# A change to a kernel

A Trainium2 kernel in raw Bass. Each change is traced through the code before it is run; then its result is given, and at the end why.

## The inputs

From the reference program:

~~~python
D_MODEL = 1024
BATCH = 1
SEQ = 512
DEPTH = 1
CHUNK = 64
D_MIX = D_MODEL
D_POOL = D_MIX // 2
D_LRU = D_MIX - D_POOL
POOL_WINDOWS = (2, 4, 8, 16)
POOL_GROUPS = len(POOL_WINDOWS)
POOL_GW = D_POOL // POOL_GROUPS
LRU_HEADS = 8
LRU_HD = D_LRU // LRU_HEADS
CONV_W = 4
LRU_C = 8.0
PEER_HEADS = 8
PEER_NKEYS = 128
PEER_N = PEER_NKEYS * PEER_NKEYS
PEER_DKEY = 256
PEER_TOPK = 16
PEER_BLOCK = 128
LN_EPS = 1e-5
ALPHA = (2.0 * DEPTH) ** 0.25
BETA = (8.0 * DEPTH) ** -0.25
kernel_name = "hybrid_pool_rglru_peer_deepnorm_adaln"
_drawn_inputs = setup_inputs
def setup_inputs(seed: int = 0) -> dict:
    key = jax.random.key(seed)
    ks = jax.random.split(key, 32)
    f32 = jnp.float32
    D = D_MODEL
    L = DEPTH
    def nrm(k, shape, s):
        return jax.random.normal(k, shape, f32) * s
    gate_slots = jnp.repeat(jnp.array([0.0, 0.0, 1.0, 0.0, 0.0, 1.0], f32), D)
    a_c = jax.random.uniform(ks[15], (L, D_LRU), f32, 0.9, 0.999)
    a0 = a_c ** (1.0 / LRU_C)
    return {
        "x": nrm(ks[0], (BATCH, SEQ, D), 1.0),
        "c": nrm(ks[1], (BATCH, D), 1.0),
        "ln0_g": 1.0 + nrm(ks[2], (D,), 0.02),
        "ln0_b": nrm(ks[3], (D,), 0.02),
        "ada_w": nrm(ks[4], (L, D, 6 * D), 0.2 * D ** -0.5),
        "ada_b": gate_slots + nrm(ks[5], (L, 6 * D), 0.02),
        "w_in": nrm(ks[6], (L, D, D_POOL + 2 * D_LRU), D ** -0.5),
        "pool_w": nrm(ks[7], (L, POOL_GROUPS, POOL_GW, POOL_GW), POOL_GW ** -0.5),
        "pool_scale": 1.0 + nrm(ks[8], (L, D_POOL), 0.02),
        "conv_w": nrm(ks[9], (L, CONV_W, 1, D_LRU), CONV_W ** -0.5),
        "conv_b": nrm(ks[10], (L, D_LRU), 0.02),
        "lru_wa": nrm(ks[11], (L, LRU_HEADS, LRU_HD, LRU_HD), LRU_HD ** -0.5),
        "lru_ba": nrm(ks[12], (L, LRU_HEADS, LRU_HD), 0.02),
        "lru_wx": nrm(ks[13], (L, LRU_HEADS, LRU_HD, LRU_HD), LRU_HD ** -0.5),
        "lru_bx": nrm(ks[14], (L, LRU_HEADS, LRU_HD), 0.02),
        "lru_lambda": jnp.log(a0) - jnp.log1p(-a0),
        "w_out": nrm(ks[16], (L, D_MIX, D), BETA * D_MIX ** -0.5),
        "ln1_g": 1.0 + nrm(ks[17], (L, D), 0.02),
        "ln1_b": nrm(ks[18], (L, D), 0.02),
        "peer_wq": nrm(ks[19], (L, D, PEER_HEADS * PEER_DKEY), D ** -0.5),
        "peer_k1": nrm(ks[20], (L, PEER_NKEYS, PEER_DKEY // 2), (PEER_DKEY // 2) ** -0.5),
        "peer_k2": nrm(ks[21], (L, PEER_NKEYS, PEER_DKEY // 2), (PEER_DKEY // 2) ** -0.5),
        "peer_u": nrm(ks[22], (L, PEER_N, D), D ** -0.5),
        "peer_v": nrm(ks[23], (L, PEER_N, D), BETA),
        "ln2_g": 1.0 + nrm(ks[24], (L, D), 0.02),
        "ln2_b": nrm(ks[25], (L, D), 0.02),
    }
def setup_inputs(seed=0):
    import zlib
    import numpy as np
    out = dict(_drawn_inputs(seed))
    spreads = {}
    factors = {'lru_ba': 19.445, 'lru_bx': 5.725, 'ln2_g': 8.167, 'ln2_b': 8.021, 'pool_scale': 2.791}
    for name, (base, spread) in spreads.items():
        noise = np.random.default_rng([zlib.crc32(name.encode()), seed]).standard_normal(out[name].shape)
        drawn = base * np.exp(spread * noise) if base else spread * noise
        out[name] = __import__('jax').numpy.asarray(drawn.astype(out[name].dtype))
    for name, factor in factors.items():
        out[name] = (out[name] * factor).astype(out[name].dtype)
    return out
~~~

## The kernel

This version passes the check below. Parts that the changes do not touch are left out, as marked.

~~~python
from contextlib import ExitStack
import concourse.bass as bass
from concourse import mybir
from concourse.alu_op_type import AluOpType as ALU
F32 = mybir.dt.float32
F32R = mybir.dt.float32r
F16 = mybir.dt.float16
U32 = mybir.dt.uint32
ACT = mybir.ActivationFunctionType
AX = mybir.AxisListType
P = 128
D = 1024
KD = D // P
S = 512
TB = S // P
NMOD = 6
WINDOWS = (2, 4, 8, 16)
NG = len(WINDOWS)
CONV_W = 4
H = 8
DK = 256
NK = 128
K = 16
PICKS = H * K
CHUNK_C = 512
PIECES = ([("ada", j) for j in range(4)] + [("win", 1), ("ada", 4), ("ada", 5), ("win", 0), ("ada", 6), ("ada", 7)]
          + [("win", 2), ("ada", 8), ("ada", 9), ("wout", 0), ("wout", 1), ("ada", 10)]
          + [("wq", 0), ("ada", 11), ("wq", 1), ("wq", 2), ("wq", 3)])
GATE_PIECES = (4, 5, 10, 11)
SLOTS = 4
SLOT_OF = [n % SLOTS for n in range(len(PIECES) - 5)] + [0, 3, 1, 2, 3]
CAND_A = 4 * K
CAND = CAND_A + (K - 4) * 4
LN_EPS = 1e-5
ALPHA = 2.0 ** 0.25
LRU_C = 8.0
DROPPED = -3.0e38
PAD_P = max(WINDOWS)
PAD_C = 4
NT = NK
GT = 2
RT = 2 * GT
OUTS = 2 * TB
TOK = 8
STAGE_T = 64
NST = S // STAGE_T
T_TURN, T_RANK, T_SCATTER, T_STORE = 22, 24, 4 * TB, 8
T_EARLY = T_RANK + T_SCATTER + T_STORE
GATE_UP = 2.0 ** 15
COLS = {}
# ... lines 51 to 56 left out
NCOLS = _n
ROWS = ("ln0_g", "ln0_b", "ln1_g", "ln1_b", "ln2_g", "ln2_b", "gate1_b", "gate2_b")
FIN_POOL = 2
Y_BANKS = 6
BANKS_RANK = (7, 1)
BANKS_SCATTER = (7, 6)
AT_SCORES = (6, 12)
AT_EXP = 20
C_ID, C_IOTA, C_ONE, C_MEAN, C_EPS, C_CNT = 0, P, 2 * P, 3 * P, 3 * P + 1, 3 * P + 2
NCONST = C_CNT + NG * PAD_P
class Chain:
    def __init__(self, eng, sem, reg=None, per=0):
        self.eng, self.sem, self.reg, self.per, self.n = eng, sem, reg, per, 0
    def link(self, ins):
        ins.then_inc(self.sem, 1)
        self.n += 1
        self.eng.wait_ge(self.sem, self.n if self.reg is None else self.reg * self.per + self.n)
def build(nc, x, cols, rows, consts, ada_w, w_in, w_out, wq, pool_w, wa, wx, k1t, k2t, ut, v, out):
    ctx = ExitStack()
    with ctx:
        def sb(name, shape, dt=F32):
            return ctx.enter_context(nc.sbuf_tensor(name, shape, dt))
        def sem(name):
            return ctx.enter_context(nc.semaphore(name))
        gates = nc.dram_tensor("gates_dram", [NT // 2, P, NST, 2 * STAGE_T], F32, kind="Internal").ap()
        early = nc.dram_tensor("early_dram", [T_EARLY, P, S], F32, kind="Internal").ap()
        bank = [ctx.enter_context(nc.psum_tensor(f"bank{i}", [P, 512], F32)) for i in range(8)]
# ... lines 84 to 97 left out
        hsum = sb("hsum", [P, H, KD])
        hmean = sb("hmean", [P, H, KD])
        before = ExitStack()
        ARENA = 23552
        hT = before.enter_context(nc.sbuf_tensor("hT", [P, KD, S], F32))
        wbuf = before.enter_context(nc.sbuf_tensor("wbuf", [P, SLOTS * KD * CHUNK_C], F32))
        arena = before.enter_context(nc.sbuf_tensor("arena", [P, ARENA], F32))
        before.close()
        h_hi = sb("h_hi", [P, KD, S], F32R)
# ... lines 107 to 124 left out
        def vec(name, j=None):
            a, b = COLS[name]
            return col[:, a:b] if j is None else col[:, a + j:a + j + 1]
        silu_c = sc[:, 0:8]
        scale1, bias1, scale2, bias2 = (sc[:, 8 * n:8 * n + 8] for n in (1, 2, 3, 4))
# ... lines 130 to 132 left out
        h2T = wbuf[:, 3 * KD * CHUNK_C:].rearrange("p (k n) -> p k n", k=KD)
        piece_buf = wbuf[:, :].rearrange("p (s k n) -> p s k n", s=SLOTS, k=KD)
# ... lines 135 to 187 left out
                "decay_ready", "a_ready", "tanh_ready", "b_square_ready", "b_root_ready", "gated_x_ready",
                "gelu_ready", "lru_ready", "mod_part_ready", "gate_bias_landed", "gate_rows_ready", "y_summed", "y_read",
                "residual_scaled", "residual_ready"))
        (s_hmean, s_centre, s_qmm, s_qev, s_smm, s_sev, s_routed, s_eq, s_eqmul, s_e1e2, s_qsd,
         s_shift, s_exp, s_wt, s_hot, s_scmm, s_scev) = (
            sem(n) for n in (
                "head_mean_ready", "wq_centred", "q_summed", "q_ready", "scores_summed", "scores_ready",
                "scores_ranked", "match_ready", "match_times_index", "experts_ready",
                "q_sd_ready", "values_shifted", "exp_ready", "weights_ready",
                "onehots_ready", "scatter_bank_full", "scatter_bank_read"))
        s_hhi, s_hlo, s_uhi, s_ulo, s_vhi, s_vlo, s_whi, s_wlo, s_keyof = (
            sem(n) for n in ("h_hi_ready", "h_lo_ready", "u_hi_ready", "u_lo_ready", "v_hi_ready", "v_lo_ready",
                             "weighted_hi_ready", "weighted_lo_ready", "key_table_ready"))
# ... lines 201 to 208 left out
        s_cv, s_cl, s_cs, s_cf, s_ff = (sem(n) for n in ("vector_step", "route_step", "softmax_step",
                                                   "final_step", "final_stats"))
        src = {"ada": ada_w, "win": w_in, "wout": w_out, "wq": wq}
        at_piece = {p: n for n, p in enumerate(PIECES)}
        ada_order = [j for name, j in PIECES if name == "ada"]
        win_order = [j for name, j in PIECES if name == "win"]
        def piece(name, j):
            return piece_buf[:, SLOT_OF[at_piece[(name, j)]]]
        def wait_piece(eng, name, j):
            n = at_piece[(name, j)]
            eng.wait_ge(s_piece[SLOT_OF[n]], 16 * SLOT_OF[:n + 1].count(SLOT_OF[n]))
        def used_up(n):
            name, j = PIECES[n]
            if name == "ada":
                return s_part, ada_order.index(j) + 1
            if name == "win":
                return s_zmm, 4 * (win_order.index(j) + 1)
            if name == "wout":
                return s_ymm, 2 * TB
            return s_centre, 2 * (j + 1)
        def query_weights(h, half):
            at = (h % 2) * DK + half * P
            return piece("wq", h // 2)[:, :, at:at + P]
        def both_of(tables, at):
            return tables[:, :, bass.ds(at, TOK)].unsqueeze(2).to_broadcast([P, 2, P, TOK])
        def of(table, at):
            return table[:, bass.ds(at, TOK)].unsqueeze(1).to_broadcast([P, P, TOK])
# ... lines 236 to 247 left out
            def load_u(i, c):
                tile = i * RT + (c + RT)
                sp.wait_ge(s_ulo, i * RT + (c + 1))
                sp.dma_start(u_raw[:, c % RT:c % RT + 1], ut[bass.ds(tile, 1)]
                             .rearrange("a p k n -> p a k n")).then_inc(s_u[c % RT], 16)
            def store_early(i, c):
                tile = i * RT + c
                sp.wait_ge(s_act, i * RT + (c + 1))
                sp.dma_start(early[bass.ds(tile, 1)].rearrange("a p n -> p a n"),
                             gelu_out[:, c % GT:c % GT + 1, :]).then_inc(s_spill[c % GT], 16)
# ... lines 258 to 320 left out
        def _(pool):
            def load_rows(g, b):
                for row, name in ((row_g, g), (row_b, b)):
                    r = ROWS.index(name)
                    pool.dma_start(row[:, :], rows[r:r + 1, :].to_broadcast([P, D])).then_inc(s_rows, 16)
            def load_gate_bias(name):
                r = ROWS.index(name)
                pool.dma_start(row_gate[:, :], rows[r:r + 1, :].to_broadcast([P, D])).then_inc(s_gatein, 16)
# ... lines 329 to 335 left out
            pool.dma_start(pw, pool_w.rearrange("g i j -> i g j")).then_inc(s_gatew, 16)
            def affine(nth, n):
                if n == 0:
                    pool.wait_ge(s_tr, KD * (nth + 1))
                    pool.wait_ge(s_rows, 32 * (nth + 1))
                tb = n % TB
                if n < TB:
                    pool.tensor_tensor(xt[:, tb, :], xt[:, tb, :], row_g[:, :], ALU.mult).then_inc(s_x0mul, 1)
                else:
                    pool.wait_ge(s_x0mul, TB * nth + tb + 1)
                    pool.tensor_tensor(xt[:, tb, :], xt[:, tb, :], row_b[:, :], ALU.add).then_inc(s_x0, 1)
            pool.wait_ge(s_piece[3], 16)
            load_rows("ln0_g", "ln0_b")
# ... lines 349 to 353 left out
            pool.wait_ge(s_sig, 8)
            for c in range(4):
                pool.tensor_tensor(gi[:, c, :], gi[:, c, :], xc[:, c, :], ALU.mult).then_inc(s_ix, 1)
            pool.wait_ge(s_ymm, 2 * TB)
            pool.wait_ge(s_yres, 2 * TB)
            load_gate_bias("gate2_b")
            def centre(h):
                pool.wait_ge(s_hmean, h + 1)
                w = piece("wq", h // 2)[:, :, (h % 2) * DK:(h % 2 + 1) * DK]
                pool.tensor_tensor(w, w, hmean[:, h, :].unsqueeze(2).to_broadcast([P, KD, DK]), ALU.add
                                   ).then_inc(s_centre, 1)
            def lo_wq(h):
                for half in range(2):
                    pool.wait_ge(s_qhi, 2 * h + half + 1)
                    pool.tensor_tensor(u_lo[:, half], query_weights(h, half), u_hi[:, half].bitcast(F32), ALU.subtract
                                       ).then_inc(s_qlo, 1)
            pool.dma_start(keys[:, 0, :], k1t).then_inc(s_keys, 16)
            pool.dma_start(keys[:, 1, :], k2t).then_inc(s_keys, 16)
            for a in range(4):
                centre(a)
                lo_wq(a)
            for h, ahead in enumerate(((), (4, 5), (6, 7), ())):
                for a in ahead:
                    centre(a)
                    lo_wq(a)
                pool.wait_ge(s_eq, h + 1)
                eb = eq_b.rearrange("p (t j) a -> p t j a", t=TB)
                pool.tensor_tensor(eb, eb, s_posf[:, 1].unsqueeze(2).to_broadcast([P, TB, K, K]),
                                   ALU.mult).then_inc(s_eqmul, 1)
            def split_u(i, c):
                pool.wait_ge(s_uhi, i * RT + (c + 1))
                pool.tensor_tensor(u_lo[:, c % GT], u_raw[:, c % RT], u_hi[:, c % GT].bitcast(F32), ALU.subtract
                                   ).then_inc(s_ulo, 1)
            def split_v(s, n):
                pool.wait_ge(s_vhi, n + 1)
                pool.tensor_tensor(v_lo[:, s, :], v_raw[:, s, :], v_hi[:, s, :].bitcast(F32), ALU.subtract
                                   ).then_inc(s_vlo, 1)
# ... lines 391 to 422 left out
            for tb in range(FIN_POOL):
                pool.wait_ge(s_fnorm, tb + 1)
                pool.tensor_tensor(xt[:, tb, :], xt[:, tb, :], row_g[:, :], ALU.mult).then_inc(s_fing, 1)
                pool.wait_ge(s_fing, tb + 1)
                pool.tensor_tensor(xt[:, tb, :], xt[:, tb, :], row_b[:, :], ALU.add).then_inc(s_fin[tb], 1)
        @block.scalar
        def _(act):
# ... lines 430 to 434 left out
            act.wait_ge(s_absl, 1)
            act.activation(t4[2], t4[0], ACT.Exp, scale=-1.0).then_inc(s_expl, 1)
            def root_of_variance(nth):
                for tb in range(TB):
                    act.wait_ge(s_aggr, TB * nth + tb + 1)
                    act.activation(sd[:, tb:tb + 1], mv[:, tb, 1:2], ACT.Sqrt, bias=eps).then_inc(s_sd, 1)
            def modulate(nth, banks, scale, bias):
                act.wait_ge(s_sc, nth + 1)
                for k in range(KD):
                    made = bank[banks[k % len(banks)]][:, :]
                    act.wait_ge(s_tr, KD * nth + k + 1)
                    if nth:
                        act.activation(h_hi[:, k, :], made, ACT.Identity, bias=bias[:, k:k + 1],
                                       scale=scale[:, k:k + 1]).then_inc(s_hhi, 1)
                    act.activation((hT, h2T)[nth][:, k, :], made, ACT.Identity, bias=bias[:, k:k + 1],
                                   scale=scale[:, k:k + 1]).then_inc(s_h, 1)
            root_of_variance(0)
            modulate(0, (2, 3, 4, 5), scale1, bias1)
            act.wait_ge(s_zero, 4)
            for n in range(12):
                dst = (zx[:, n % 4, PAD_C:], zp[:, n % 4, PAD_P:], zg[:, n % 4, :])[n // 4]
                act.wait_ge(s_zmm, n + 1)
                act.activation(dst, bank[n % 2][:, :], ACT.Copy).then_inc(s_zev, 1)
            act.wait_ge(s_zev, 12)
            for c in range(4):
                act.activation(zg[:, c, :], zg[:, c, :], ACT.Gelu_apprx_tanh).then_inc(s_gelu, 1)
            for n in range(8):
                c, dst, bias = n // 2, (gr, gi)[n % 2], ("lru_ba", "lru_bx")[n % 2]
                act.wait_ge(s_gmm, n + 1)
                act.activation(dst[:, c, :], bank[4 + n % 2][:, :], ACT.Sigmoid, bias=vec(bias, c)).then_inc(s_sig, 1)
            for g in range(NG):
                act.wait_ge(s_poolmm, g + 1)
# ... lines 467 to 470 left out
            for c in range(4):
                act.activation(pa[:, c, PAD_P:], gr[:, c, :], ACT.Exp, scale=decay[:, c:c + 1]).then_inc(s_a, 1)
            act.wait_ge(s_a, 4)
            for c in range(4):
                act.activation(gr[:, c, :], gr[:, c, :], ACT.Tanh, scale=ndecay[:, c:c + 1]).then_inc(s_th, 1)
            for c in range(4):
                act.wait_ge(s_bsq, c + 1)
                act.activation(pb[:, c, PAD_P:], pb[:, c, PAD_P:], ACT.Sqrt).then_inc(s_sqrt, 1)
            root_of_variance(1)
            act.wait_ge(s_part, len(ada_order))
            modulate(1, (4, 5), scale2, bias2)
            def hi_wq(h, half):
                act.wait_ge(s_centre, h + 1)
                if h:
                    act.wait_ge(s_qmm, 2 * h + half - 1)
                act.activation(u_hi[:, half], query_weights(h, half), ACT.Copy).then_inc(s_qhi, 1)
            def queries(i, par, h, first):
                if not first:
                    act.wait_ge(s_smm, h - 1)
                for half in range(2):
                    act.wait_ge(s_qmm, h * 2 + (half + 1))
                    act.activation(qT[:, par, half, :], bank[half][:, :], ACT.Copy)
                    act.activation(sq[:, par, half, :], bank[half][:, :], ACT.Square).then_inc(s_qev, 1)
                    if h + 1 < H:
                        hi_wq(h + 1, half)
            def scores(par, h, first):
                act.wait_ge(s_smm, h + 1)
                if not first:
                    act.wait_ge(s_routed, h - 1)
                for b in range(2):
                    act.activation(s_all[:, par, 2 * b:2 * b + 2, :],
                                   bank[(2, 5)[par] + b][:, :].rearrange("p (t n) -> p t n", t=2), ACT.Copy
                                   ).then_inc(s_sev, 1)
            def hi_u(i, c):
                act.wait_ge(s_u[c % RT], i * 16 + 16 * (c // RT + 1))
                if c >= GT or not isinstance(i, int):
                    act.wait_ge(s_amm, i * RT + (c - (GT - 1)))
                act.activation(u_hi[:, c % GT], u_raw[:, c % RT], ACT.Copy).then_inc(s_uhi, 1)
            def early_gelu(i, c, banks):
                act.wait_ge(s_amm, i * RT + (c + 1))
                if c >= GT or not isinstance(i, int):
                    act.wait_ge(s_spill[c % GT], i * 32 + 16 * (c // GT))
                act.activation(gelu_out[:, c % GT, :], bank[banks[c % GT]][:, :], ACT.Gelu_apprx_tanh
                               ).then_inc(s_act, 1)
                hi_u(i, c + GT)
            def rank_tiles(a, b):
                for n in range(a, b):
                    early_gelu(0, n, BANKS_RANK)
            act.wait_ge(s_ymm, 2 * TB)
            hi_wq(0, 0)
            hi_wq(0, 1)
            queries(0, 0, 0, True)
            queries(0, 1, 1, True)
            scores(0, 0, True)
# ... lines 525 to 534 left out
            scores(1, H - 1, False)
            act.activation(pk[:, 0, :], bank[4][:, 0:TB * H], ACT.Sqrt, bias=eps).then_inc(s_qsd, 1)
            rank_tiles(AT_SCORES[1], AT_EXP)
            act.wait_ge(s_shift, 1)
            act.activation(vs, wt, ACT.Exp).then_inc(s_exp, 1)
            rank_tiles(AT_EXP, T_TURN)
            for n, (dst, scale) in enumerate(((i1T, 1.0), (i2T, 1.0), (wT[:, 0:S // 2], GATE_UP), (wT[:, S // 2:], GATE_UP))):
                act.wait_ge(s_scmm, n + 1)
                src_at = slice(0, S) if n < 2 else slice((n - 2) * S // 2, (n - 1) * S // 2)
                act.activation(dst, bank[n][:, src_at], ACT.Copy, scale=scale).then_inc(s_scev, 1)
            for n in range(T_TURN, T_RANK):
                early_gelu(0, n, BANKS_SCATTER)
# ... lines 547 to 558 left out
            def hi_v(s, landed, free):
                act.wait_ge(s_v[s], landed)
                if free is not None:
                    act.wait_ge(s_vmm, free)
                act.activation(v_hi[:, s, :], v_raw[:, s, :], ACT.Copy).then_inc(s_vhi, 1)
# ... lines 564 to 569 left out
            def gelu(i, c, first):
                act.wait_ge(s_amm, i * RT + (c + 1))
                if first:
                    act.wait_ge(s_spill[c % GT], 16 * T_EARLY // GT)
                else:
                    act.wait_ge(s_w, i * RT + (c - (GT - 1)))
                act.activation(gelu_out[:, c % GT, :], bank[c % RT][:, :], ACT.Gelu_apprx_tanh).then_inc(s_act, 1)
# ... lines 577 to 600 left out
            for tb in range(TB):
                act.wait_ge(s_ff, tb + 1)
                act.activation(sd[:, tb:tb + 1], mv[:, tb, 1:2], ACT.Sqrt, bias=eps).then_inc(s_fsd, 1)
                act.wait_ge(s_frs, tb + 1)
                act.activation(xt[:, tb, :], xt[:, tb, :], ACT.Identity, bias=nmean[:, tb:tb + 1],
                               scale=rstd[:, tb:tb + 1]).then_inc(s_fnorm, 1)
        @block.tensor
        def _(pe):
            def modulation(j):
                n = ada_order.index(j)
                pe.wait_ge(s_part, n + 1)
                if j in GATE_PIECES:
                    mm = pe.matmul(bank[(6, 3)[j % 2]][:, :], ones, part[:, n % 2, :], start=True, stop=True)
                else:
                    for m in range(4):
                        mm = pe.matmul(bank[7][:, 4 * j + m:4 * j + m + 1], part[:, n % 2, m * P:(m + 1) * P],
                                       ones[:, 0:1], start=True, stop=True)
                mm.then_inc(s_modmm, 1)
            def transposes(nth, banks, chunks=range(KD)):
                pe.wait_ge(s_ln, TB * (nth + 1))
                for k in chunks:
                    if k >= len(banks):
                        pe.wait_ge(s_h, KD * nth + k - len(banks) + 1)
                    for tb in range(TB):
                        mm = pe.transpose(bank[banks[k % len(banks)]][:, tb * P:(tb + 1) * P],
                                          xt[:, tb, k * P:(k + 1) * P], ident)
                    mm.then_inc(s_tr, 1)
            pe.wait_ge(s_cst, 16)
            transposes(0, (2, 3, 4, 5), range(4))
            for j in range(4):
                modulation(j)
            transposes(0, (2, 3, 4, 5), range(4, KD))
            pe.wait_ge(s_h, KD)
            for n in range(12):
                wait_piece(pe, "win", win_order[n // 4])
# ... lines 636 to 664 left out
            def mixer_output(n, chunks):
                for k in chunks:
                    mm = pe.matmul(bank[n % Y_BANKS][:, :], yT[:, k, (n // 2) * P:(n // 2 + 1) * P],
                                   piece("wout", n % 2)[:, k, :], start=(k == 0), stop=(k == KD - 1))
                return mm
# ... lines 670 to 672 left out
            for n in range(2 * TB):
                if n >= Y_BANKS:
                    pe.wait_ge(s_yres, n - Y_BANKS + 1)
                mixer_output(n, range(NG if n < Y_BANKS else 0, KD)).then_inc(s_ymm, 1)
            transposes(1, (4, 5))
            pe.wait_ge(s_yres, 2 * TB)
            modulation(10)
            modulation(11)
            def thrice(out, k, n, pairs):
                (a_hi, a_lo), (b_hi, b_lo) = pairs
                pe.matmul(out, a_hi, b_hi, start=(k == 0), stop=False)
                pe.matmul(out, a_hi, b_lo, start=False, stop=False)
                return pe.matmul(out, a_lo, b_hi, start=False, stop=(k == n - 1))
            def queries(par, h, first):
                for half in range(2):
                    pe.wait_ge(s_qlo, 2 * h + half + 1)
                    if not first:
                        pe.wait_ge(s_qev, h * 2 + (half - 1))
                    for k in range(KD):
                        if first:
                            pe.wait_ge(s_hlo, k + 1)
                        mm = thrice(bank[half][:, :], k, KD, ((u_hi[:, half, k, :], u_lo[:, half, k, :]),
                                                              (h_hi[:, k, :], h_lo[:, k, :])))
                    mm.then_inc(s_qmm, 1)
            def scores(par, h, first, var_at):
                pe.wait_ge(s_qev, h * 2 + 2)
                if not first:
                    pe.wait_ge(s_sev, h * 2 - 2)
                for tb in range(TB):
                    for half in range(2):
                        at = (tb % 2) * DK + half * NK
                        pe.matmul(bank[(2, 5)[par] + tb // 2][:, at:at + NK],
                                  qT[:, par, half, tb * P:(tb + 1) * P], keys[:, half, :], start=True, stop=True)
                for tb in range(TB):
                    for half in range(2):
                        mm = pe.matmul(bank[4][:, var_at(tb)], sq[:, par, half, tb * P:(tb + 1) * P], mean_col,
                                       start=(half == 0), stop=(half == 1))
                mm.then_inc(s_smm, 1)
            def static_at(h):
                return lambda tb: slice(h * TB + tb, h * TB + tb + 1)
            def register_at(h):
                return lambda tb: bass.ds(h * TB + tb, 1)
            pe.wait_ge(s_h, 2 * KD)
            pe.wait_ge(s_yres, 2 * TB)
            queries(0, 0, True)
            queries(1, 1, False)
            pe.wait_ge(s_keys, 32)
# ... lines 720 to 730 left out
            def expert_inputs(i, c, b, free, chunks=range(KD)):
                if 0 in chunks:
                    pe.wait_ge(s_ulo, i * RT + (c + 1))
                    if free is not None:
                        pe.wait_ge(s_act, free)
                for k in chunks:
                    mm = thrice(bank[b][:, :], k, KD, ((u_hi[:, c % GT, k, :], u_lo[:, c % GT, k, :]),
                                                       (h_hi[:, k, :], h_lo[:, k, :])))
                if KD - 1 in chunks:
                    mm.then_inc(s_amm, 1)
# ... lines 741 to 783 left out
            def values(g2, o, n, first):
                t, d = slice(o // 2 * P, (o // 2 + 1) * P), slice(o % 2 * 512, (o % 2 + 1) * 512)
                if not first:
                    pe.wait_ge(s_acc, n - 3)
                for j in range(GT):
                    s = GT * g2 + j
                    mm = thrice(bank[4 + o % 4][:, :], j, GT, ((w_hi[:, s, t], w_lo[:, s, t]),
                                                               (v_hi[:, s, d], v_lo[:, s, d])))
                mm.then_inc(s_vmm, 1)
# ... lines 793 to 819 left out
        def _(ve):
            steps = Chain(ve, s_cv)
            link = steps.link
            def block_stats(tb):
                for b in range(2):
                    last = ve.bn_stats(st[:, tb, b, :], xt[:, tb, b * 512:(b + 1) * 512])
                link(last)
                ve.bn_aggr(mv[:, tb, :], st[:, tb, :, :]).then_inc(s_aggr, 1)
            def normalise(nth, tb):
                ve.wait_ge(s_sd, TB * nth + tb + 1)
                link(ve.reciprocal(rstd[:, tb:tb + 1], sd[:, tb:tb + 1]))
                ve.wait_ge(s_aggr, TB * nth + tb + 1)
                ve.tensor_scalar(xt[:, tb, :], xt[:, tb, :], mv[:, tb, 0:1], rstd[:, tb:tb + 1],
                                 ALU.subtract, ALU.mult).then_inc(s_ln, 1)
            def partial_modulation(j):
                n = ada_order.index(j)
                wait_piece(ve, "ada", j)
                if n >= 2:
                    ve.wait_ge(s_modmm, n - 1)
                for k in range(KD):
                    if k == 0:
                        link(ve.tensor_scalar(part[:, n % 2, :], piece("ada", j)[:, k, :], silu_c[:, k:k + 1],
                                              None, ALU.mult))
                        continue
                    last = ve.scalar_tensor_tensor(out=part[:, n % 2, :], in0=piece("ada", j)[:, k, :],
                                                   scalar=silu_c[:, k:k + 1], in1=part[:, n % 2, :],
                                                   op0=ALU.mult, op1=ALU.add)
                    if k < KD - 1:
                        link(last)
                last.then_inc(s_part, 1)
            def add_gate_row(nth):
                ve.wait_ge(s_gatein, 16 * (nth + 1))
                for b in range(2):
                    ve.wait_ge(s_modmm, ada_order.index(GATE_PIECES[2 * nth + b]) + 1)
                    part_row = row_gate[:, b * 512:(b + 1) * 512]
                    ve.tensor_tensor(part_row, part_row, bank[(6, 3)[b]][:, :], ALU.add).then_inc(s_rowg, 1)
            def read_mod(a, b, pieces):
                ve.wait_ge(s_modmm, pieces)
                o = COLS["ada_b"][0]
                link(ve.tensor_tensor(mod[:, a:b], bank[7][:, a:b], col[:, o + a:o + b], ALU.add))
            def scales(shift, scale, g, b, out_scale, out_bias):
                ve.scalar_tensor_tensor(out=out_scale, in0=mod[:, scale:scale + 8], scalar=1.0, in1=vec(g),
                                        op0=ALU.add, op1=ALU.mult)
                link(ve.scalar_tensor_tensor(out=out_bias, in0=mod[:, scale:scale + 8], scalar=1.0, in1=vec(b),
                                             op0=ALU.add, op1=ALU.mult))
                ve.tensor_tensor(out_bias, out_bias, mod[:, shift:shift + 8], ALU.add).then_inc(s_sc, 1)
# ... lines 866 to 936 left out
            for c in range(4):
                ve.wait_ge(s_th, c + 1)
                ve.scalar_tensor_tensor(out=pb[:, c, PAD_P:], in0=pb[:, c, PAD_P:], scalar=1.0, in1=gr[:, c, :],
                                        op0=ALU.add, op1=ALU.mult).then_inc(s_bsq, 1)
            for c in range(4):
                ve.wait_ge(s_sqrt, c + 1)
# ... lines 943 to 951 left out
                ve.tensor_tensor(yT[:, NG + c, :], xc[:, c, :], zg[:, c, :], ALU.mult).then_inc(s_lru, 1)
            read_mod(24, 40, 10)
            scales(24, 32, "ln1_g", "ln1_b", scale2, bias2)
            ve.wait_ge(s_rowg, 2)
            ve.wait_ge(s_x0, TB)
            ve.wait_ge(s_lru, 4)
            partial_modulation(10)
            for tb in range(TB):
                for half in range(2):
                    n = 2 * tb + half
                    ve.wait_ge(s_ymm, n + 1)
                    ve.tensor_tensor(zg[:, n % 4, :], bank[n % Y_BANKS][:, :], row_gate[:, half * 512:(half + 1) * 512],
                                     ALU.mult).then_inc(s_yres, 1)
                ve.wait_ge(s_yres, 2 * tb + 2)
                for half in range(2):
                    piece_x = xt[:, tb, half * 512:(half + 1) * 512]
# ... lines 968 to 972 left out
                    normalise(1, tb - 1)
                else:
                    partial_modulation(11)
            normalise(1, TB - 1)
            def head_means(i):
                for par in range(2):
                    w = piece_buf[:, bass.ds(i, 1), :, par * DK:(par + 1) * DK]
                    last = ve.tensor_reduce(hsum[:, bass.ds(i * 2 + par, 1), :], w, AX.X, ALU.add)
                return last
            def scaled_means(i):
                last = ve.tensor_scalar(hmean[:, bass.ds(i * 2, 1), :], hsum[:, bass.ds(i * 2, 1), :],
                                        -1.0 / DK, None, ALU.mult).then_inc(s_hmean, 1)
                ve.tensor_scalar(hmean[:, bass.ds(i * 2 + 1, 1), :], hsum[:, bass.ds(i * 2 + 1, 1), :],
                                 -1.0 / DK, None, ALU.mult).then_inc(s_hmean, 1)
            def top_k(parts, step, done=None):
                for val, idx, data in parts:
                    last = ve.max(val[:, 0:8], data)
                step(last)
                for val, idx, data in parts:
                    ve.max_index(idx[:, 0:8], val[:, 0:8], data)
                for val, idx, data in parts:
                    last = ve.match_replace(data, val[:, 0:8], data, DROPPED)
                step(last)
                for val, idx, data in parts:
                    last = ve.max(val[:, 8:16], data)
                step(last)
                for val, idx, data in parts:
                    last = ve.max_index(idx[:, 8:16], val[:, 8:16], data)
                return last
            ci = c_idx.rearrange("p t k -> p (t k)").bitcast(U32)
            dci = [dec[:, n, :].bitcast(U32) for n in range(4)]
            ka, kb, low = dec[:, 4, :], dec[:, 5, :], dec[:, 6, :]
            iota16 = iota[:, 0:K].unsqueeze(1).to_broadcast([P, TB * K, K])
            def route(par, h, chain, on_pool):
                def step(ins):
                    chain.link(ins)
                    ve.sem_inc(s_turn, 1)
                ve.wait_ge(s_sev, h * 2 + 2)
                ve.sem_inc(s_turn, 1)
                last = top_k([(s_val[:, half, tb, :], s_pos[:, half, tb, :].bitcast(U32),
                               s_all[:, par, tb, half * NK:(half + 1) * NK])
                              for tb in range(TB) for half in range(2)], step)
                last.then_inc(s_routed, 1)
                ve.wait_ge(s_routed, h + 1)
                ve.tensor_copy(s_posf, s_pos.bitcast(U32))
                ve.tensor_tensor(cand[:, :, 0:CAND_A].rearrange("p t (a b) -> p t a b", a=4),
                                 s_val[:, 0, :, 0:4].unsqueeze(3).to_broadcast([P, TB, 4, K]),
                                 s_val[:, 1, :, :].unsqueeze(2).to_broadcast([P, TB, 4, K]), ALU.add)
                step(ve.tensor_tensor(cand[:, :, CAND_A:].rearrange("p t (a b) -> p t a b", a=K - 4),
                                      s_val[:, 0, :, 4:].unsqueeze(3).to_broadcast([P, TB, K - 4, 4]),
                                      s_val[:, 1, :, 0:4].unsqueeze(2).to_broadcast([P, TB, K - 4, 4]), ALU.add))
                step(top_k([(c_val[:, tb, :], c_idx[:, tb, :].bitcast(U32), cand[:, tb, :]) for tb in range(TB)], step))
                ve.tensor_copy(vs[:, :, bass.ds(h * K, K)], c_val)
                ve.tensor_scalar(dci[0], ci, 2, None, ALU.logical_shift_right)
                ve.tensor_scalar(dci[1], ci, 4, None, ALU.logical_shift_right)
                ve.tensor_scalar(dci[2], ci, 12, None, ALU.bitwise_and)
                step(ve.tensor_scalar(dci[3], ci, 3, None, ALU.bitwise_and))
                ve.scalar_tensor_tensor(out=ka, in0=dci[0], scalar=-12.0, in1=dci[1], op0=ALU.add, op1=ALU.max)
                step(ve.scalar_tensor_tensor(out=low, in0=ci, scalar=float(CAND_A), in1=dci[2],
                                             op0=ALU.is_lt, op1=ALU.mult))
                step(ve.tensor_tensor(kb, low, dci[3], ALU.add))
                ve.tensor_tensor(eq_b, kb.unsqueeze(2).to_broadcast([P, TB * K, K]), iota16, ALU.is_equal
                                 ).then_inc(s_eq, 1)
                step(ve.tensor_tensor(eq_a, ka.unsqueeze(2).to_broadcast([P, TB * K, K]), iota16, ALU.is_equal))
                ea = eq_a.rearrange("p (t j) a -> p t j a", t=TB)
                eb = eq_b.rearrange("p (t j) a -> p t j a", t=TB)
                last = ve.tensor_tensor(ea, ea, s_posf[:, 0].unsqueeze(2).to_broadcast([P, TB, K, K]), ALU.mult)
                if not on_pool:
                    last = ve.tensor_tensor(eb, eb, s_posf[:, 1].unsqueeze(2).to_broadcast([P, TB, K, K]), ALU.mult)
                step(last)
                ve.tensor_reduce(e1[:, :, bass.ds(h * K, K)], ea, AX.X, ALU.add)
                if on_pool:
                    ve.wait_ge(s_eqmul, h + 1)
                ve.tensor_reduce(e2[:, :, bass.ds(h * K, K)], eb, AX.X, ALU.add).then_inc(s_e1e2, 1)
            wait_piece(ve, "wq", 0)
            link(head_means(0))
            scaled_means(0)
            for k in range(KD):
                ve.wait_ge(s_hhi, k + 1)
                ve.wait_ge(s_h, KD + k + 1)
                ve.tensor_tensor(h_lo[:, k, :], h2T[:, k, :], h_hi[:, k, :].bitcast(F32), ALU.subtract
                                 ).then_inc(s_hlo, 1)
            add_gate_row(1)
            wait_piece(ve, "wq", 1)
            link(head_means(1))
            scaled_means(1)
            wait_piece(ve, "wq", 2)
            wait_piece(ve, "wq", 3)
            per = 1 + 2 * STEPS_ROUTE
            with ve.Fori(0, 2) as i:
                chain = Chain(ve, s_cl, i, per)
                chain.link(head_means(i + 2))
                scaled_means(i + 2)
                route(0, i * 2, chain, True)
                route(1, i * 2 + 1, chain, True)
                assert chain.n == per, chain.n
            chain = Chain(ve, s_cl)
            chain.n = 2 * per
            for h in range(4, H):
                route(h % 2, h, chain, False)
            link = Chain(ve, s_cs).link
            ve.wait_ge(s_qsd, 1)
            link(ve.reciprocal(pk[:, 1, :], pk[:, 0, :]))
            v4 = vs.rearrange("p t (h k) -> p t h k", h=H)
            w4 = wt.rearrange("p t (h k) -> p t h k", h=H)
            full = [P, TB, H, K]
            link(ve.tensor_tensor(v4, v4, pk[:, 1, :].rearrange("p (h t) -> p t h", h=H).unsqueeze(3).to_broadcast(full),
                                  ALU.mult))
            ve.tensor_tensor(w4, v4, v4[:, :, :, 0:1].to_broadcast(full), ALU.subtract).then_inc(s_shift, 1)
            ve.tensor_copy(key_of, iota.unsqueeze(2).to_broadcast([P, P, TOK]))
            ve.wait_ge(s_exp, 1)
# ... lines 1084 to 1107 left out
            def split_u(i, c):
                ve.wait_ge(s_uhi, i * RT + (c + 1))
                ve.tensor_tensor(u_lo[:, c % GT], u_raw[:, c % RT], u_hi[:, c % GT].bitcast(F32), ALU.subtract
                                 ).then_inc(s_ulo, 1)
# ... lines 1112 to 1130 left out
            def add_up(o, n):
                ve.wait_ge(s_vmm, n + 1)
                part = acc[:, o // 2, (o % 2) * 512:(o % 2 + 1) * 512]
                ve.tensor_tensor(part, part, bank[4 + o % 4][:, :], ALU.add).then_inc(s_acc, 1)
            def group(i, g2, first, is_early, ahead, last):
                g = i * 2 + g2
                if not first:
                    ve.wait_ge(s_acc, g * OUTS)
                for j in range(GT):
                    if not last:
                        c = (g2 + 1) * GT + j
                        weigh(i, c, is_early, None if first else g * OUTS)
                        if ahead:
                            split_u(i, c + GT)
                    for o in range(j * OUTS // GT, (j + 1) * OUTS // GT):
                        add_up(o, g * OUTS + o)
# ... lines 1147 to 1167 left out
            def scale_and_bias(tb):
                ve.wait_ge(s_fsd, tb + 1)
                link(ve.reciprocal(rstd[:, tb:tb + 1], sd[:, tb:tb + 1]))
                ve.scalar_tensor_tensor(out=nmean[:, tb:tb + 1], in0=mv[:, tb, 0:1], scalar=-1.0,
                                        in1=rstd[:, tb:tb + 1], op0=ALU.mult, op1=ALU.mult).then_inc(s_frs, 1)
# ... lines 1173 to 1190 left out
STEPS_ROUTE = 13
def constants():
    import numpy as np
    a = np.zeros((P, NCONST), np.float32)
    a[:, C_ID:C_ID + P] = np.eye(P)
    a[:, C_IOTA:C_IOTA + P] = np.arange(P)
    a[:, C_ONE:C_ONE + P] = 1.0
    a[:, C_MEAN] = 1.0 / DK
    a[:, C_EPS] = LN_EPS
    for g, w in enumerate(WINDOWS):
        for t in range(PAD_P):
            a[:, C_CNT + g * PAD_P + t] = 1.0 / min(t + 1, w)
    return a
def kernel(x, c, ln0_g, ln0_b, ada_w, ada_b, w_in, pool_w, pool_scale, conv_w, conv_b,
# ... lines 1205 to 1209 left out
    def chunks(a):
        return np.asarray(a).reshape(-1, P).T
    def pieces(w):
        w = np.asarray(w).reshape(KD, P, -1, CHUNK_C)
        return np.ascontiguousarray(w.transpose(2, 1, 0, 3))
# ... lines 1215 to 1228 left out
    ins = {n: nc.dram_tensor(n + "_dram", a.shape, F32, kind="ExternalInput").ap() for n, a in arrays.items()}
    out = nc.dram_tensor("out_dram", (S, D), F32, kind="ExternalOutput").ap()
# ... lines 1231 to 1235 left out
~~~

## The check

Each version is built for the chip and then run in the instruction-level simulator with its race detector on. The run must end, and the outputs must be finite and agree with the reference within bounds. A version can fail by a data race, a semaphore race, a deadlock, NaN or inf, wrong values, a read of memory that it has not written, or a refusal by the build. The simulator fills memory that was never written with NaN and refuses most reads of bytes that still belong to an earlier tile.

## Change 1, to the kernel above

~~~diff
--- before.py
+++ after.py
@@ -57,6 +57,7 @@
 NCOLS = _n
 ROWS = ("ln0_g", "ln0_b", "ln1_g", "ln1_b", "ln2_g", "ln2_b", "gate1_b", "gate2_b")
 FIN_POOL = 2
+BANKS_H = (4, 5, 0, 1)
 Y_BANKS = 6
 BANKS_RANK = (7, 1)
 BANKS_SCATTER = (7, 6)
@@ -188,11 +189,11 @@
                 "decay_ready", "a_ready", "tanh_ready", "b_square_ready", "b_root_ready", "gated_x_ready",
                 "gelu_ready", "lru_ready", "mod_part_ready", "gate_bias_landed", "gate_rows_ready", "y_summed", "y_read",
                 "residual_scaled", "residual_ready"))
-        (s_hmean, s_centre, s_qmm, s_qev, s_smm, s_sev, s_routed, s_eq, s_eqmul, s_e1e2, s_qsd,
+        (s_hmean, s_centre, s_qmm, s_qev, s_smm, s_sev, s_routed, s_e1e2, s_qsd,
          s_shift, s_exp, s_wt, s_hot, s_scmm, s_scev) = (
             sem(n) for n in (
                 "head_mean_ready", "wq_centred", "q_summed", "q_ready", "scores_summed", "scores_ready",
-                "scores_ranked", "match_ready", "match_times_index", "experts_ready",
+                "scores_ranked", "experts_ready",
                 "q_sd_ready", "values_shifted", "exp_ready", "weights_ready",
                 "onehots_ready", "scatter_bank_full", "scatter_bank_read"))
         s_hhi, s_hlo, s_uhi, s_ulo, s_vhi, s_vlo, s_whi, s_wlo, s_keyof = (
@@ -354,14 +355,15 @@
             pool.wait_ge(s_sig, 8)
             for c in range(4):
                 pool.tensor_tensor(gi[:, c, :], gi[:, c, :], xc[:, c, :], ALU.mult).then_inc(s_ix, 1)
-            pool.wait_ge(s_ymm, 2 * TB)
-            pool.wait_ge(s_yres, 2 * TB)
-            load_gate_bias("gate2_b")
             def centre(h):
                 pool.wait_ge(s_hmean, h + 1)
                 w = piece("wq", h // 2)[:, :, (h % 2) * DK:(h % 2 + 1) * DK]
                 pool.tensor_tensor(w, w, hmean[:, h, :].unsqueeze(2).to_broadcast([P, KD, DK]), ALU.add
                                    ).then_inc(s_centre, 1)
+            centre(0)
+            pool.wait_ge(s_ymm, 2 * TB)
+            pool.wait_ge(s_yres, 2 * TB)
+            load_gate_bias("gate2_b")
             def lo_wq(h):
                 for half in range(2):
                     pool.wait_ge(s_qhi, 2 * h + half + 1)
@@ -369,17 +371,10 @@
                                        ).then_inc(s_qlo, 1)
             pool.dma_start(keys[:, 0, :], k1t).then_inc(s_keys, 16)
             pool.dma_start(keys[:, 1, :], k2t).then_inc(s_keys, 16)
-            for a in range(4):
-                centre(a)
-                lo_wq(a)
-            for h, ahead in enumerate(((), (4, 5), (6, 7), ())):
-                for a in ahead:
-                    centre(a)
-                    lo_wq(a)
-                pool.wait_ge(s_eq, h + 1)
-                eb = eq_b.rearrange("p (t j) a -> p t j a", t=TB)
-                pool.tensor_tensor(eb, eb, s_posf[:, 1].unsqueeze(2).to_broadcast([P, TB, K, K]),
-                                   ALU.mult).then_inc(s_eqmul, 1)
+            lo_wq(0)
+            for h in range(1, H):
+                centre(h)
+                lo_wq(h)
             def split_u(i, c):
                 pool.wait_ge(s_uhi, i * RT + (c + 1))
                 pool.tensor_tensor(u_lo[:, c % GT], u_raw[:, c % RT], u_hi[:, c % GT].bitcast(F32), ALU.subtract
@@ -443,11 +438,9 @@
                 for k in range(KD):
                     made = bank[banks[k % len(banks)]][:, :]
                     act.wait_ge(s_tr, KD * nth + k + 1)
-                    if nth:
-                        act.activation(h_hi[:, k, :], made, ACT.Identity, bias=bias[:, k:k + 1],
-                                       scale=scale[:, k:k + 1]).then_inc(s_hhi, 1)
-                    act.activation((hT, h2T)[nth][:, k, :], made, ACT.Identity, bias=bias[:, k:k + 1],
-                                   scale=scale[:, k:k + 1]).then_inc(s_h, 1)
+                    dst, done = ((hT, s_h), (h_hi, s_hhi))[nth]
+                    act.activation(dst[:, k, :], made, ACT.Identity, bias=bias[:, k:k + 1],
+                                   scale=scale[:, k:k + 1]).then_inc(done, 1)
             root_of_variance(0)
             modulate(0, (2, 3, 4, 5), scale1, bias1)
             act.wait_ge(s_zero, 4)
@@ -477,8 +470,6 @@
                 act.wait_ge(s_bsq, c + 1)
                 act.activation(pb[:, c, PAD_P:], pb[:, c, PAD_P:], ACT.Sqrt).then_inc(s_sqrt, 1)
             root_of_variance(1)
-            act.wait_ge(s_part, len(ada_order))
-            modulate(1, (4, 5), scale2, bias2)
             def hi_wq(h, half):
                 act.wait_ge(s_centre, h + 1)
                 if h:
@@ -493,6 +484,10 @@
                     act.activation(sq[:, par, half, :], bank[half][:, :], ACT.Square).then_inc(s_qev, 1)
                     if h + 1 < H:
                         hi_wq(h + 1, half)
+            act.wait_ge(s_ymm, 2 * TB)
+            hi_wq(0, 0)
+            hi_wq(0, 1)
+            modulate(1, BANKS_H, scale2, bias2)
             def scores(par, h, first):
                 act.wait_ge(s_smm, h + 1)
                 if not first:
@@ -516,9 +511,6 @@
             def rank_tiles(a, b):
                 for n in range(a, b):
                     early_gelu(0, n, BANKS_RANK)
-            act.wait_ge(s_ymm, 2 * TB)
-            hi_wq(0, 0)
-            hi_wq(0, 1)
             queries(0, 0, 0, True)
             queries(0, 1, 1, True)
             scores(0, 0, True)
@@ -674,7 +666,7 @@
                 if n >= Y_BANKS:
                     pe.wait_ge(s_yres, n - Y_BANKS + 1)
                 mixer_output(n, range(NG if n < Y_BANKS else 0, KD)).then_inc(s_ymm, 1)
-            transposes(1, (4, 5))
+            transposes(1, BANKS_H)
             pe.wait_ge(s_yres, 2 * TB)
             modulation(10)
             modulation(11)
@@ -952,6 +944,16 @@
                 ve.tensor_tensor(yT[:, NG + c, :], xc[:, c, :], zg[:, c, :], ALU.mult).then_inc(s_lru, 1)
             read_mod(24, 40, 10)
             scales(24, 32, "ln1_g", "ln1_b", scale2, bias2)
+            def head_means(i):
+                for par in range(2):
+                    w = piece_buf[:, bass.ds(i, 1), :, par * DK:(par + 1) * DK]
+                    last = ve.tensor_reduce(hsum[:, bass.ds(i * 2 + par, 1), :], w, AX.X, ALU.add)
+                return last
+            def scaled_means(i):
+                ve.tensor_scalar(hmean[:, bass.ds(i * 2, 1), :], hsum[:, bass.ds(i * 2, 1), :],
+                                 -1.0 / DK, None, ALU.mult).then_inc(s_hmean, 1)
+                ve.tensor_scalar(hmean[:, bass.ds(i * 2 + 1, 1), :], hsum[:, bass.ds(i * 2 + 1, 1), :],
+                                 -1.0 / DK, None, ALU.mult).then_inc(s_hmean, 1)
             ve.wait_ge(s_rowg, 2)
             ve.wait_ge(s_x0, TB)
             ve.wait_ge(s_lru, 4)
@@ -973,17 +975,10 @@
                     normalise(1, tb - 1)
                 else:
                     partial_modulation(11)
+                    wait_piece(ve, "wq", 0)
+                    link(head_means(0))
+                    scaled_means(0)
             normalise(1, TB - 1)
-            def head_means(i):
-                for par in range(2):
-                    w = piece_buf[:, bass.ds(i, 1), :, par * DK:(par + 1) * DK]
-                    last = ve.tensor_reduce(hsum[:, bass.ds(i * 2 + par, 1), :], w, AX.X, ALU.add)
-                return last
-            def scaled_means(i):
-                last = ve.tensor_scalar(hmean[:, bass.ds(i * 2, 1), :], hsum[:, bass.ds(i * 2, 1), :],
-                                        -1.0 / DK, None, ALU.mult).then_inc(s_hmean, 1)
-                ve.tensor_scalar(hmean[:, bass.ds(i * 2 + 1, 1), :], hsum[:, bass.ds(i * 2 + 1, 1), :],
-                                 -1.0 / DK, None, ALU.mult).then_inc(s_hmean, 1)
             def top_k(parts, step, done=None):
                 for val, idx, data in parts:
                     last = ve.max(val[:, 0:8], data)
@@ -1003,7 +998,7 @@
             dci = [dec[:, n, :].bitcast(U32) for n in range(4)]
             ka, kb, low = dec[:, 4, :], dec[:, 5, :], dec[:, 6, :]
             iota16 = iota[:, 0:K].unsqueeze(1).to_broadcast([P, TB * K, K])
-            def route(par, h, chain, on_pool):
+            def route(par, h, chain):
                 def step(ins):
                     chain.link(ins)
                     ve.sem_inc(s_turn, 1)
@@ -1031,24 +1026,19 @@
                 step(ve.scalar_tensor_tensor(out=low, in0=ci, scalar=float(CAND_A), in1=dci[2],
                                              op0=ALU.is_lt, op1=ALU.mult))
                 step(ve.tensor_tensor(kb, low, dci[3], ALU.add))
-                ve.tensor_tensor(eq_b, kb.unsqueeze(2).to_broadcast([P, TB * K, K]), iota16, ALU.is_equal
-                                 ).then_inc(s_eq, 1)
+                ve.tensor_tensor(eq_b, kb.unsqueeze(2).to_broadcast([P, TB * K, K]), iota16, ALU.is_equal)
                 step(ve.tensor_tensor(eq_a, ka.unsqueeze(2).to_broadcast([P, TB * K, K]), iota16, ALU.is_equal))
                 ea = eq_a.rearrange("p (t j) a -> p t j a", t=TB)
                 eb = eq_b.rearrange("p (t j) a -> p t j a", t=TB)
-                last = ve.tensor_tensor(ea, ea, s_posf[:, 0].unsqueeze(2).to_broadcast([P, TB, K, K]), ALU.mult)
-                if not on_pool:
-                    last = ve.tensor_tensor(eb, eb, s_posf[:, 1].unsqueeze(2).to_broadcast([P, TB, K, K]), ALU.mult)
-                step(last)
+                ve.tensor_tensor(ea, ea, s_posf[:, 0].unsqueeze(2).to_broadcast([P, TB, K, K]), ALU.mult)
+                step(ve.tensor_tensor(eb, eb, s_posf[:, 1].unsqueeze(2).to_broadcast([P, TB, K, K]), ALU.mult))
                 ve.tensor_reduce(e1[:, :, bass.ds(h * K, K)], ea, AX.X, ALU.add)
-                if on_pool:
-                    ve.wait_ge(s_eqmul, h + 1)
                 ve.tensor_reduce(e2[:, :, bass.ds(h * K, K)], eb, AX.X, ALU.add).then_inc(s_e1e2, 1)
-            wait_piece(ve, "wq", 0)
-            link(head_means(0))
-            scaled_means(0)
+            ve.wait_ge(s_part, len(ada_order))
             for k in range(KD):
                 ve.wait_ge(s_hhi, k + 1)
+                ve.tensor_scalar(h2T[:, k, :], bank[BANKS_H[k % len(BANKS_H)]][:, :], scale2[:, k:k + 1],
+                                 bias2[:, k:k + 1], ALU.mult, ALU.add).then_inc(s_h, 1)
                 ve.wait_ge(s_h, KD + k + 1)
                 ve.tensor_tensor(h_lo[:, k, :], h2T[:, k, :], h_hi[:, k, :].bitcast(F32), ALU.subtract
                                  ).then_inc(s_hlo, 1)
@@ -1063,13 +1053,15 @@
                 chain = Chain(ve, s_cl, i, per)
                 chain.link(head_means(i + 2))
                 scaled_means(i + 2)
-                route(0, i * 2, chain, True)
-                route(1, i * 2 + 1, chain, True)
+                route(0, i * 2, chain)
+                route(1, i * 2 + 1, chain)
                 assert chain.n == per, chain.n
-            chain = Chain(ve, s_cl)
-            chain.n = 2 * per
-            for h in range(4, H):
-                route(h % 2, h, chain, False)
+            with ve.Fori(2, H // 2) as i:
+                chain = Chain(ve, s_cl, i, per - 1)
+                chain.n = 2
+                route(0, i * 2, chain)
+                route(1, i * 2 + 1, chain)
+                assert chain.n == per + 1, chain.n
             link = Chain(ve, s_cs).link
             ve.wait_ge(s_qsd, 1)
             link(ve.reciprocal(pk[:, 1, :], pk[:, 0, :]))
~~~

### Trace

1. The hunks in order.
 - `BANKS_H = (4, 5, 0, 1)` is a new constant.
 - `s_eq` and `s_eqmul` leave both the name tuple and the string tuple.
 - Pool: `centre(0)` moves ahead of the gate-bias load. The remaining work is `lo_wq(0)`, then `centre(h)`, `lo_wq(h)` for h = 1..7. The `eq_b` multiply is gone.
 - ACT: `modulate(1)` writes only `h_hi` (`s_hhi`). `hi_wq(0, *)` runs before it, and the wait on `s_part` is dropped.
 - PE: `transposes(1, BANKS_H)` uses four banks.
 - DVE: `head_means(0)` and `scaled_means(0)` move into the `tb` loop. `route` loses `on_pool`. DVE now writes `h2T` from PSUM and increments `s_h`. Heads 4..7 run in `Fori(2, H // 2)`.

2. Name tuples: nine names on the first target line plus eight on the second make 17. The strings are six, two, four and three, the last row starting at "onehots_ready", "scatter_bank_full". Counted singly: head_mean, wq_centred, q_summed, q_ready, scores_summed, scores_ready, scores_ranked, experts, q_sd, values_shifted, exp, weights, onehots, bank_full, bank_read are 15. The targets recounted: s_hmean, s_centre, s_qmm, s_qev, s_smm, s_sev, s_routed, s_e1e2, s_qsd are nine, and s_shift, s_exp, s_wt, s_hot, s_scmm, s_scev are six, so 15. The first figure was wrong; the two sides match. Every printed use of the removed names is removed.

3. Are banks 0 and 1 free when PE transposes into them? `mixer_output(n)` uses `bank[n % 6]`, so n = 0..7 use banks 0,1,2,3,4,5,0,1. DVE reads them under `s_yres`. PE waits `s_ln >= 8`, and the eighth increment is `normalise(1, 3)`, after the residual of tb = 3, which itself follows `ve.wait_ge(s_yres, 8)`. All eight reads are done. Banks 4 and 5 close by the same wait.

4. Bank reuse inside the second modulation. For k = 0..3 PE needs no `s_h`. For k = 4 it waits `s_h >= 8 + 4 - 4 + 1 = 9`; for k = 7, 12. Value 9 comes from DVE's `h2T` write for k = 0, which follows `ve.wait_ge(s_hhi, 1)`, thus ACT's read of bank 4 too. Both readers are finished before PE overwrites bank 4. While DVE reads chunk k, ACT can read only a later chunk in another bank, since its chunk k+4 needs `s_tr` from a PE write gated by DVE. No PSUM collision is left: the Trainium skill's PSUM page counts even two reads in one bank and quadrant as a collision, and `s_hhi` separates the pair.

5. Next user of banks 0 and 1: PE `queries(0, 0, True)` follows `pe.wait_ge(s_h, 2 * KD)`, i.e. 16, the DVE read for k = 7. The modulations 10 and 11 between use banks 6 and 3, after `s_yres >= 8`.

6. `s_h` now has two incrementing engines. ACT supplies 1..8 in `modulate(0)`; DVE supplies 9..16. Can a DVE increment satisfy a wait meant for ACT? DVE's first is behind `s_hhi >= 1`, produced by ACT after all of `modulate(0)`, and the PE had to pass `s_h >= 8` before the mixer work at all. The two sets are ordered.

7. `h2T` is `wbuf` slot 3. `PIECES` has 21 entries, so `SLOT_OF` ends with [0, 3, 1, 2, 3]: wq0 slot 0, ada11 slot 3, wq1 slot 1, wq2 slot 2, wq3 slot 3. Does the dropped ACT wait expose ada11? ACT no longer writes `h2T`; the new writer, DVE, has `ve.wait_ge(s_part, len(ada_order))` = 12, set by its own `partial_modulation(11)`. The wq3 load's gate is left out; `h_lo` reading `h2T` was already its last reader and remains so.

8. Operands of the new DVE instruction: one PSUM tensor, two `[P, 1]` fp32 scalars, fp32 SBUF output. The PSUM limit is one tensor input. The scalars: `bias2` is written by DVE itself with `then_inc(s_sc, 1)` and no direct wait. The Trainium skill's VectorE page says a same-engine read after write needs a semaphore. ACT waits `s_sc >= 2` before any `s_hhi`, and DVE waits `s_hhi`, so the write is covered; `scale2` precedes the `link`. `h_lo` reads `h2T` after `ve.wait_ge(s_h, KD + k + 1)`, the completion of that very write.

9. Values: DVE computes x*scale+bias while ACT's affine is fused with one rounding. The gap is an fp32 rounding, and `h_lo = h2T - h_hi` absorbs ACT's side: `h_hi + h_lo` is about `h2T`. No visible error.

10. Earlier `hi_wq(0, *)`: is anything under `u_hi` still live? The layout of `u_hi` and the arena (`carve`) is left out. ACT first runs `root_of_variance(1)`, which waits `s_aggr` up to 8, i.e. the statistics of block 3, taken after that block's residual used `zg`. Then come `s_centre >= 1` and `s_ymm >= 8`, the last read of `yT`. What remains in use afterwards includes `xt`, `mv`, `sd`, `rstd`, the identity, `part` and `scale2`/`bias2`. `xt`, `mv`, `sd`, `rstd` serve the final phase too, and `part` was not ordered before the old `hi_wq` either, because modulations 10 and 11 follow the transposes. The place of the identity and the `sc` columns is unseen; no printed line makes `u_hi` overlap them. `u_lo` follows `s_qhi`, hence the same waits.

11. Early means: at tb = 0 DVE waits wq0. Its slot 0 was last ada9, released by `s_part` 10; ada11 needs `s_part` 11, from `partial_modulation(10)` before the loop. `partial_modulation(11)` needs `s_modmm >= 10`, from modulations 0..9. `hsum` and `hmean` sit before the overlay, so they are not under the arena. `centre(0)` waits `s_hmean >= 1`, after the linked reduction read slot 0. No cycle: DVE at tb = 0 needs PE's mixer results and modulations 0..9, the loads of ada11 and wq0, and earlier Pool work.

12. Pool chain: `lo_wq(0)` needs `s_qhi`, from ACT after `centre(0)`. `centre(2)` needs `s_hmean` 3, after DVE's `h2T` loop and `add_gate_row(1)`, which needs modulations 10 and 11, before PE's queries, and gatein 32, whose DMA Pool issues before `lo_wq(0)`. `centre(4)` needs 5, at the start of the first `Fori` trip; `centre(6)` needs 7, in trip i = 1, after routes 0 and 1. ACT's `queries(3)` asks for `centre(4)`, already possible in trip 0; scores 0 and 1 do not need `centre(6)`. `lo_wq(h)` overwrites `u_lo[half]` after `s_qhi = 2h+half+1`, which ACT gave after `s_qmm >= 2h+half-1`, PE's last read for head h-1. No deadlock appears.

13. Route: steps are 3 + 1 + 4 + 1 + 1 + 1 + 1 + 1 = 13, equal to `STEPS_ROUTE`; `per` = 27. The first loop ends with `s_cl` at 54. In the second, i = 2 and n = 3 waits 2*26 + 3 = 55; the trip ends at n = 28, value 80. For i = 3 the first wait is 78 + 3 = 81 and the last 106. `per + 1` = 28 agrees with the assert. The last slice is `bass.ds(7 * 16, 16)`, ending at 128. `s_turn` still rises 14 per route.

14. `eq_b` is now written, multiplied and reduced on DVE only. The `step` on `eq_a` follows the `eq_b` write, and the `step` on the `eb` product covers the `ea` product before both reductions, as VectorE is strict FIFO.

15. Forecast: no printed line leads to a fault. The riskiest new access is DVE's PSUM read beside ACT and PE, closed by `ve.wait_ge(s_hhi, k + 1)` and PE's wait on `s_h`. The residual doubt is the unseen overlay under `u_hi`. The version should pass.

Verdict before the run: it passes the check (chance of passing: 87 in 100).

### Result

The version passed the check.

## Why change 1 passed

A near version failed with a data race:

~~~text
PsumBankConflict: PSUM bank conflict (core 0): Activation READ(bank4) and the earlier DVE READ(bank4) both use PSUM bank 4, partitions 0-31, and nothing orders them: the earlier instruction is DVE instruction #238 and engine Activation is only synchronized with DVE instructions through #237.
[cut]
~~~

From that version to this one:

~~~diff
--- before.py
+++ after.py
@@ -614,6 +614,4 @@
                     if k >= len(banks):
                         pe.wait_ge(s_h, KD * nth + k - len(banks) + 1)
-                        if nth:
-                            pe.wait_ge(s_hhi, k - len(banks) + 1)
                     for tb in range(TB):
                         mm = pe.transpose(bank[banks[k % len(banks)]][:, tb * P:(tb + 1) * P],
@@ -708,5 +706,4 @@
                 return lambda tb: bass.ds(h * TB + tb, 1)
             pe.wait_ge(s_h, 2 * KD)
-            pe.wait_ge(s_hhi, KD)
             pe.wait_ge(s_yres, 2 * TB)
             queries(0, 0, True)
@@ -1040,9 +1037,8 @@
             ve.wait_ge(s_part, len(ada_order))
             for k in range(KD):
-                ve.wait_ge(s_tr, KD + k + 1)
+                ve.wait_ge(s_hhi, k + 1)
                 ve.tensor_scalar(h2T[:, k, :], bank[BANKS_H[k % len(BANKS_H)]][:, :], scale2[:, k:k + 1],
                                  bias2[:, k:k + 1], ALU.mult, ALU.add).then_inc(s_h, 1)
                 ve.wait_ge(s_h, KD + k + 1)
-                ve.wait_ge(s_hhi, k + 1)
                 ve.tensor_tensor(h_lo[:, k, :], h2T[:, k, :], h_hi[:, k, :].bitcast(F32), ALU.subtract
                                  ).then_inc(s_hlo, 1)
~~~

The place most easily broken is the second modulation, where one PSUM bank filled by PE now has two readers: ACT, writing `h_hi`, and DVE, writing `h2T`. The skill's PSUM page counts two engines in one bank and quadrant as a collision, reads against reads included, and the checker's message applies the same rule.

`ve.wait_ge(s_hhi, k + 1)` ahead of DVE's `tensor_scalar` keeps it right: DVE opens the bank of chunk k only after ACT's read of it has completed. PE refills that bank for chunk k + 4 only after DVE's `s_h`, so ACT's next read there is also behind DVE. The same chain makes `pe.wait_ge(s_h, 2 * KD)` cover both readers before the queries write banks 0 and 1.

In the near version DVE waited only `ve.wait_ge(s_tr, KD + k + 1)`, the event that also releases ACT. Both engines could then read the bank together. The message names this: Activation READ(bank4) and DVE READ(bank4), "nothing orders them". The `s_hhi` wait stood after DVE's read, and PE's extra `s_hhi` waits ordered PE with ACT, not ACT with DVE. Bank 4 serves chunks 0 and 4; which of them is meant is not printed, likely chunk 0.

On a chip. No chip run of this version is shown, and a pass in the simulator leaves that open.

The trace in hindsight. The forecast was right. Step 4 decided it: it named the read-against-read rule and the `s_hhi` wait, and step 15 ranked that access riskiest.

Step 2's first count, eight targets on the second line and 17 in all, is wrong; the step itself corrects it to six and 15. Step 12 holds: pieces 0 and 1 are averaged before the loop and trip i averages piece i + 2, so the 7 that `centre(6)` needs comes in trip 1, after the routes of heads 0 and 1.

Step 10 rested on the left-out `carve` lines; the pass settles that doubt and the overlay doubt in step 15 for the simulator only.

To carry over. When a second engine starts reading a PSUM bank that another engine also reads, check that one reader waits on the other's completion, not merely on the producer, and that the bank's refill waits on the later reader.
